# A change to a kernel

A Trainium2 kernel in Tile. Each change is traced through the code before it is run; then its result is given, and at the end why.

## The inputs

From the reference program:

~~~python
D_MODEL = 1024
BATCH = 1
SEQ = 256
DEPTH = 2
HY_WIDTH = 512
HY_SHORT = 3
HY_BANDS = 16
HY_EMB = 1 + 2 * HY_BANDS
HY_FILT = 64
HY_TARGET = 1e-2
HY_FAST_PCT = 0.3
HY_SLOW_PCT = 1.5
S5_WIDTH = 512
S5_GROUP = 16
S5_GROUPS = S5_WIDTH // S5_GROUP
S5_STATE = 64
SSD_WIDTH = 1024
SSD_HEADDIM = 64
SSD_HEADS = SSD_WIDTH // SSD_HEADDIM
SSD_GROUPS = 2
SSD_STATE = 128
SSD_CONV = 5
SSD_CHUNK = 128
FFN_HIDDEN = 2816
FFN_CONV = 3
N_BRANCH = 3
EPS = 1e-6
HY_IN = 3 * HY_WIDTH
SSD_BC = SSD_GROUPS * SSD_STATE
SSD_XBC = SSD_WIDTH + 2 * SSD_BC
GATE_COLS = N_BRANCH * D_MODEL
IN_COLS = HY_IN + S5_WIDTH + SSD_WIDTH + SSD_XBC + 2 * SSD_HEADS + GATE_COLS
IN_SPLITS = (HY_IN,
             HY_IN + S5_WIDTH,
             HY_IN + S5_WIDTH + SSD_WIDTH,
             HY_IN + S5_WIDTH + SSD_WIDTH + SSD_XBC,
             HY_IN + S5_WIDTH + SSD_WIDTH + SSD_XBC + 2 * SSD_HEADS)
kernel_name = 'hybrid_hyena_s5_ssd_encoder'
_first_inputs = setup_inputs
~~~

The reference program's inputs, by name, type and shape:

~~~text
x: float32 [1, 256, 1024]
norm_mix: float32 [2, 1024]
w_in: float32 [2, 1024, 7712]
hy_short_w: float32 [2, 3, 1536]
hy_short_b: float32 [2, 1536]
hy_w1: float32 [2, 33, 64]
hy_b1: float32 [2, 64]
hy_freq: float32 [2, 2, 64]
hy_w2: float32 [2, 64, 64]
hy_b2: float32 [2, 64]
hy_w3: float32 [2, 64, 1024]
hy_decay: float32 [2, 1024]
hy_bias: float32 [2, 512]
s5_a_re: float32 [2, 2, 32, 64]
s5_a_im: float32 [2, 2, 32, 64]
s5_log_dt: float32 [2, 2, 32]
s5_b_re: float32 [2, 2, 32, 64, 16]
s5_b_im: float32 [2, 2, 32, 64, 16]
s5_c_re: float32 [2, 2, 32, 16, 64]
s5_c_im: float32 [2, 2, 32, 16, 64]
s5_d: float32 [2, 512]
s5_w_glu: float32 [2, 512, 512]
s5_b_glu: float32 [2, 512]
ssd_conv_w: float32 [2, 5, 1536]
ssd_conv_b: float32 [2, 1536]
ssd_a_log: float32 [2, 2, 16]
ssd_dt_bias: float32 [2, 2, 16]
ssd_d: float32 [2, 16]
ssd_norm: float32 [2, 1024]
p_a: float32 [2, 512, 1024]
p_b: float32 [2, 512, 1024]
p_c: float32 [2, 1024, 1024]
w_out: float32 [2, 1024, 1024]
norm_ffn: float32 [2, 1024]
ffn_up: float32 [2, 1024, 5632]
ffn_conv_w: float32 [2, 3, 5632]
ffn_conv_b: float32 [2, 5632]
ffn_down: float32 [2, 2816, 1024]
norm_final: float32 [1024]
~~~

## The kernel

This version passes the check below. Parts that the changes do not touch are left out, as marked.

~~~python
import math
from contextlib import ExitStack
import numpy as np
import concourse.bass as bass
import concourse.tile as tile
from concourse import mybir
from concourse._compat import with_exitstack
F32 = mybir.dt.float32
F32R = mybir.dt.float32r
I32 = mybir.dt.int32
AF = mybir.ActivationFunctionType
ALU = mybir.AluOpType
PSUM = bass.MemoryType.PSUM
DRAM = bass.MemoryType.DRAM
P = 128
L = 256
D = 1024
KD = 8
HT = 4
XT = 12
FT = 22
EPS = 1e-6
PV = {}
_off = 0
for _name, _n in (("norm_mix", 8), ("hy_w", 36), ("hy_b", 12), ("hy_bias", 4), ("cv_w", 60), ("cv_b", 12),
                  ("ssd_d", 8), ("ssd_norm", 8), ("norm_ffn", 8), ("ff_w", 132), ("ff_b", 44), ("b_glu", 4)):
    PV[_name] = _off
    _off += _n
NPV = _off
CO = {}
# ... lines 31 to 33 left out
    _off += _n
NCO = _off
UNITS = {}
_off = 0
for _name, _n in (("xbc", 12), ("s5u", 4), ("hy", 12), ("z", 8), ("ga", 8), ("pa", 4), ("gc", 8), ("pc", 8),
                  ("glu", 2), ("gb", 8), ("pb", 4), ("wout", 8), ("up", 44), ("down", 22)):
    UNITS[_name] = _off
    _off += _n
NUNIT = _off
NFM = 33
RPRI = 20000
RU = 4
RF = 4
FO = ('xzzzzxehszzezeszbesebsbbxxxxehsxhsexhefshshhhhhhhmkcaacdddddldvdvd', 'xezbzesbebzsbsxeexqxxsxxhxhhhehsfzeszhezsshhhhhhmkdzdzadadldvdddv')
GW = ((1, 'a', 0),)
TB = 1
TBO = 0
PR = {'unit': 4000, 'split': 8000, 'hy_w': 8000, 'cv_w': 4000, 'ff_w': 4000, 'ssd': 1000, 'gen': 0, 'run': 20000}
SZ = ()
SX = (1,)
NRAW = 4
NHI = 3
NLO = 4
RSQRT = 1597463007.0
MAGIC = 12582912.0
TWO_PI = 2.0 * math.pi
PI_A = 6.28125
PI_B = 0.0019350051879882812
PI_C = TWO_PI - PI_A - PI_B
PI_F = 3.1415925
@with_exitstack
def encoder(ctx: ExitStack, tc: tile.TileContext, a: dict, out: bass.AP):
    nc = tc.nc
    NL = a["wts"].shape[0]
    pool = lambda name, bufs, **kw: ctx.enter_context(tc.tile_pool(name=name, bufs=bufs, **kw))
    cp = pool("cp", 1)
    wp = pool("wp", 3)
    hp = pool("hp", 1)
    fm = pool("fm", NFM)
    fw = pool("fw", 7)
    sb = pool("sb", 6)
    s5p = pool("s5p", 1)
    sp = pool("sp", 2)
    gp = pool("gp", 1)
    psm = pool("psm", 3, space=PSUM)
# ... lines 79 to 81 left out
    Q = {"S": nc.sync, "A": nc.scalar, "P": nc.gpsimd}
    KTQ, YQ, DKQ, UQ, WQ, RQ = (Q[c] for c in "PAPSSA")
    V, A, T, G = nc.vector, nc.scalar, nc.tensor, nc.gpsimd
    def fmt(name, dt=F32):
        return fm.tile([P, L], dt, tag="fm", name=name)
    def fwt(name, dt=F32):
        return fw.tile([P, 512], dt, tag="fw", name=name)
    def kdt(name):
        return sp.tile([P, 512], F32, tag="R", bufs=3, name=name)
    def sbt(name):
        return sb.tile([P, 512], F32, tag="sb", name=name)
    def s5t(name):
        return s5p.tile([P, L], F32, tag="s5t", bufs=7, name=name)
    def s5w(name):
        return s5p.tile([P, 512], F32, tag="s5w", bufs=5, name=name)
    def ax5(name):
        return ps5.tile([P, 512], F32, tag="p5", name=name)
    def aux(name):
        return psa.tile([P, 512], F32, tag="ax", name=name)
    def mmt(name):
        return psm.tile([P, 512], F32, tag="mm", name=name)
    TAGS = {"a": aux, "5": ax5, "m": mmt}
    def tt(o, x, y, op):
        V.tensor_tensor(out=o, in0=x, in1=y, op=op)
    def stt(o, x, s, y, op0, op1):
        V.scalar_tensor_tensor(out=o, in0=x, scalar=s, in1=y, op0=op0, op1=op1)
    def ts(o, x, s1, s2, op0, op1):
        V.tensor_scalar(out=o, in0=x, scalar1=s1, scalar2=s2, op0=op0, op1=op1)
    def act(o, x, f, **kw):
        A.activation(out=o, in_=x, func=f, **kw)
    MUL, ADD, SUB, MIN, MAX = ALU.mult, ALU.add, ALU.subtract, ALU.min, ALU.max
    cst = cp.tile([P, NCO], F32, name="cst")
    cc = lambda n, w: cst[:, CO[n]:CO[n] + w]
    ident, ones = cc("ident", 128), cc("ones", 128)
    triU, triL = cst[:, CO["tri"]:CO["tri"] + 128], cst[:, CO["tri"] + 128:CO["tri"] + 256]
    dft = cp.tile([P, 3, 512], F32, name="dft")
    pvt = cp.tile([P, NL * NPV], F32, name="pvt")
    xt = [[hp.tile([P, 512], F32, tag=f"xt{c}{hf}", name="xt") for hf in range(2)] for c in range(2)]
    nc.scalar.dma_start(out=cst, in_=a["consts"])
    x0 = [fmt("xg") for m in range(KD)]
    for m in range(KD):
        (nc.sync if m % 2 == 0 else nc.scalar).dma_start(out=x0[m], in_=a["xT"][:, m])
    for c in range(2):
        for hf in range(2):
            nc.scalar.dma_start(out=xt[c][hf], in_=a["xtok"][c, :, hf * 512:(hf + 1) * 512])
    nc.scalar.dma_start(out=pvt, in_=a["pvec"])
    def pv(l, n, i):
        c = l * NPV + PV[n] + i
        return pvt[:, c:c + 1]
    def whole(l, u):
        raw = wp.tile([P, 1024], F32, tag="raw", bufs=NRAW, name="raw")
        WQ.dma_start(out=raw, in_=a["wts"][l, u])
        return raw
    def mac_whole(ps, w, acts):
        for k, x in enumerate(acts):
            T.matmul(ps, lhsT=w[:, k * P:(k + 1) * P], rhs=x, start=k == 0, stop=k == len(acts) - 1)
    def unit(l, u):
        raw = whole(l, u)
        hi = wp.tile([P, 1024], F32R, tag="whi", bufs=NHI, name="whi")
        lo = wp.tile([P, 1024], F32R, tag="wlo", bufs=NLO, name="wlo")
        with tc.high_priority(offset=PR["unit"]):
            A.copy(out=hi, in_=raw)
            tt(lo, raw, hi.bitcast(F32), SUB)
        return hi, lo
    def mac(ps, w, ks, acts, first=True, last=True):
        hi, lo = w
        n = len(ks)
        for i, (k, (xh, xl_)) in enumerate(zip(ks, acts)):
            wh = hi[:, k * P:(k + 1) * P]
            T.matmul(ps, lhsT=wh, rhs=xh, start=first and i == 0, stop=False)
            T.matmul(ps, lhsT=wh, rhs=xl_, start=False, stop=False)
        for i, (k, (xh, xl_)) in enumerate(zip(ks, acts)):
            T.matmul(ps, lhsT=lo[:, k * P:(k + 1) * P], rhs=xh, start=False, stop=last and i == n - 1)
    def mac_tok(ps, w, ks, acts, first, last, apart=False):
        hi, lo = w
        n = len(ks)
        for cs in (((0,), (1,)) if apart else ((0, 1),)):
            for i, k in enumerate(ks):
                for c in cs:
                    for j in range(2):
                        T.matmul(ps[c], lhsT=acts[k][j][:, c * P:(c + 1) * P], rhs=hi[:, i * 512:(i + 1) * 512],
                                 start=first and i == 0 and j == 0, stop=False)
            for i, k in enumerate(ks):
                for c in cs:
                    T.matmul(ps[c], lhsT=acts[k][0][:, c * P:(c + 1) * P], rhs=lo[:, i * 512:(i + 1) * 512],
                             start=False, stop=last and i == n - 1)
    def tok_half(l, u0, hf, acts, ps):
        n = len(acts) // 2
        for j in range(n):
            mac_tok(ps, unit(l, u0 + hf * n + j), (2 * j, 2 * j + 1), acts, j == 0, j == n - 1, j == n - 1)
    def raw_group(l, us, acts, tiles):
        ps = [t_[:, :L] for t_ in tiles]
        split_ = isinstance(acts[0], tuple)
        ws = [unit(l, u) if split_ else whole(l, u) for u in us]
        for h_ in range(2):
            for p_, w in zip(ps, ws):
                ks = range(4 * h_, 4 * h_ + 4)
                if split_:
                    mac(p_, w, ks, acts[4 * h_:4 * h_ + 4], first=h_ == 0, last=h_ == 1)
                    continue
                for k in ks:
                    T.matmul(p_, lhsT=w[:, k * P:(k + 1) * P], rhs=acts[k], start=k == 0, stop=k == KD - 1)
        return ps
    def scaled(ps, rsb, name):
        o = fmt(name)
        with tc.high_priority(offset=0):
            tt(o, ps, rsb, MUL)
        return o
    def split(src, name, scale=None, hi=None, lo=None):
        with tc.high_priority(offset=PR["split"]):
            return split_(src, name, scale, hi, lo)
    def split_(src, name, scale=None, hi=None, lo=None):
        hi = fmt(name + "h", F32R) if hi is None else hi
        lo = fmt(name + "l", F32R) if lo is None else lo
        if scale is None:
            A.copy(out=hi, in_=src)
            tt(lo, src, hi.bitcast(F32), SUB)
        else:
            act(hi, src, AF.Copy, scale=scale)
            stt(lo, src, scale, hi.bitcast(F32), MUL, SUB)
        return hi, lo
    def small(name, shape=(P, 32)):
        return sp.tile(list(shape), F32, tag="sm", bufs=22, name=name)
    def pair2(name):
        return sp.tile([P, 2], F32, tag="nm", bufs=6, name=name)
    def newton(ms):
        rs, t_ = pair2("rs"), pair2("rt")
        ri = rs.bitcast(I32)
        ts(ri, ms.bitcast(I32), 1, None, ALU.logical_shift_right, ALU.bypass)
        ts(ri, ri, -1.0, RSQRT, MUL, ADD)
        for _ in range(3):
            tt(t_, rs, rs, MUL)
            stt(t_, t_, -0.5, ms, MUL, MUL)
            stt(rs, t_, 1.5, rs, ADD, MUL)
        return rs
    def rows(rs):
        pb = aux("rb")
        for c in range(2):
            T.matmul(pb[:, c * P:(c + 1) * P], lhsT=rs[:, c:c + 1].broadcast_to([P, P]), rhs=ident,
                     start=True, stop=True)
        return pb[:, 0:L]
    class Rms:
        def __init__(self, n, scale):
            self.ps, self.n, self.m, self.scale = aux("ssq"), n, 0, scale
        def add(self, t_):
            with tc.high_priority(offset=RPRI):
                sq = fmt("sq")
                act(sq, t_, AF.Square, scale=self.scale)
                k, n = self.m, self.n
# ... lines 231 to 240 left out
            self.m += 1
        def end(self):
            ms = pair2("ms")
            ts(ms, self.ps[:, 0:2], 1.0 / (P * self.n), EPS, MUL, ADD)
            return rows(newton(ms))
    class Norm:
        def __init__(self, g):
            self.g, self.ssq = g, sp.tile([P, 2, 2], F32, tag="ssq", bufs=2, name="ssq")
            self.xg, self.raw, self.tabs = [None] * KD, [None] * KD, None
        def gain(self, m):
            return cc("g0", 8)[:, m:m + 1] if self.g == (0, "norm_mix") else pv(*self.g, m)
        def square(self, c, hf):
            junk = fwt("junk")
            act(junk, xt[c][hf], AF.Square, accum_out=self.ssq[:, hf, c:c + 1])
        def tile_(self, n, t_, m):
            return hp.tile([P, L], F32 if n == "xg" else F32R, tag=f"{t_}{m}", name=n)
        def pair(self, m, src):
            mix = self.g[1] == "norm_mix"
            hi, lo = (self.tile_("xh", "hx", m), self.tile_("xo", "hl", m)) if mix else (fmt("xh", F32R), fmt("xo", F32R))
            self.raw[m] = (hi, lo)
            if src is None:
                x = self.xg[m] = x0[m]
                V.tensor_scalar_mul(x, x, self.gain(m))
                A.copy(out=hi, in_=x)
                tt(lo, x, hi.bitcast(F32), SUB)
                return
            act(hi, src, AF.Copy, scale=self.gain(m))
            stt(lo, src, self.gain(m), hi.bitcast(F32), MUL, SUB)
        def whole(self, m, src):
            x = self.xg[m] = fmt("xg") if self.g[1] == "norm_mix" else self.tile_("xg", "hx", m)
            act(x, src, AF.Copy, scale=self.gain(m))
        def cols(self):
            ms = pair2("ms")
            tt(ms, self.ssq[:, 0], self.ssq[:, 1], ADD)
            ts(ms, ms, 1.0 / D, EPS, MUL, ADD)
            return newton(ms)
    def residual(hf, ps, nm):
        with tc.high_priority(offset=RPRI):
            pt = [aux("xT") for _ in range(2)] if nm.g else None
            for c in range(2):
                x = xt[c][hf]
                tt(x, x, ps[c], ADD)
                if nm.g:
                    for i in range(4):
                        o = (i % 2) * L + c * P
                        T.transpose(pt[i // 2][:, o:o + P], x[:, i * P:(i + 1) * P], ident)
            for f in (nm.pair, nm.whole) if nm.g else ():
                for i in range(4):
                    f(4 * hf + i, pt[i // 2][:, (i % 2) * L:(i % 2 + 1) * L])
            for c in range(2):
                nm.square(c, hf)
    def norm(l, nm, dt=None):
        with tc.high_priority(offset=RPRI):
            rs = nm.cols()
            rb = rows(rs)
            rsb = fmt("rsb")
            A.copy(out=rsb, in_=rb)
            res = []
            for m in range(KD):
                h = fmt("hn") if dt is None else hp.tile([P, L], F32, tag=f"hh{m}", name="hn")
                tt(h, nm.xg[m], rsb, MUL)
                if dt is not None:
                    q = m % 4
                    T.matmul(dt[0][32 * q:32 * q + 32, 0:L], lhsT=dt[1][:, m], rhs=h, start=m < 4, stop=m >= 4)
                    res.append(h)
                    continue
                hi = hp.tile([P, L], F32R, tag=f"hh{m}", name="hh")
                lo = hp.tile([P, L], F32R, tag=f"hl{m}", name="hl")
                A.copy(out=hi, in_=h)
                tt(lo, h, hi.bitcast(F32), SUB)
                res.append((hi, lo))
            rsh = sp.tile([P, 2], F32, tag="rsh", bufs=1, name="rsh")
            if dt is not None:
                V.tensor_scalar_mul(rsh, rs, 0.5)
            return res, rsb, rsh
    def proj(l, u, h, name, alt=None):
        ps = (alt or mmt)(name)[:, :L]
        if isinstance(h[0], tuple):
            mac(ps, unit(l, u), range(KD), h)
        else:
            mac_whole(ps, whole(l, u), h)
        return ps
    def conv(ps, l, wn, bn, i, taps, nt, name):
        with tc.high_priority(offset=PR[wn]):
            return conv_(ps, l, wn, bn, i, taps, nt, name)
    def conv_(ps, l, wn, bn, i, taps, nt, name):
        o = fmt(name)
        half = taps // 2
        act(o, ps, AF.Identity, scale=pv(l, wn, half * nt + i), bias=pv(l, bn, i))
        for j in range(taps):
            s = j - half
            if s == 0:
                continue
            lo_, hi_ = max(0, -s), min(L, L - s)
            stt(o[:, lo_:hi_], ps[:, lo_ + s:hi_ + s], pv(l, wn, j * nt + i), o[:, lo_:hi_], MUL, ADD)
        return o
    def reduce_sin(o, y, shape, nm):
        k = fmt("rk")[:, 0:shape[1]]
        r = fmt("rr")[:, 0:shape[1]]
        ts(k, y, 1.0 / TWO_PI, MAGIC, MUL, ADD)
        ts(k, k, MAGIC, None, SUB, ALU.bypass)
        stt(r, k, -PI_A, y, MUL, ADD)
        stt(r, k, -PI_B, r, MUL, ADD)
        stt(r, k, -PI_C, r, MUL, ADD)
        ts(r, r, PI_F, -PI_F, MIN, MAX)
        if o is not None:
            act(o, r, AF.Sin)
        return r
    h2 = cp.tile([P, L], F32, name="h2")
    def features():
        hyf = cp.tile([P, 4], F32, name="hyf")
        nc.scalar.dma_start(out=hyf, in_=a["hyf"])
        zw = fwt("zw")[0:33, 0:L + P]
        nc.scalar.dma_start(out=zw, in_=a["zw"])
        w2 = fmt("w2")[:, 0:64]
        nc.scalar.dma_start(out=w2, in_=a["hy_w2"])
        ps = aux("f1")
        T.matmul(ps[:, :L], lhsT=zw[:, L:L + P], rhs=zw[:, 0:L], start=True, stop=True)
        y1 = fmt("y1")
        ts(y1, ps[:, :L], hyf[:, 0:1], hyf[:, 1:2], ADD, MUL)
        h1 = fmt("h1")
        reduce_sin(h1, y1, [P, L], "f")
        ps = aux("f2")
        for l in range(NL):
            T.matmul(ps[64 * l:64 * l + 64, :L], lhsT=w2[64 * l:64 * l + 64, :], rhs=h1[64 * l:64 * l + 64, :],
                     start=True, stop=True)
        y2 = fmt("y2")
        ts(y2, ps[:, :L], hyf[:, 2:3], hyf[:, 3:4], ADD, MUL)
        reduce_sin(h2, y2, [P, L], "f")
        nc.scalar.dma_start(out=dft, in_=a["dft"])
    def filter_loads(l):
        res = []
        for d in range(2):
            cols = slice(d * 512, (d + 1) * 512)
            w3 = fwt("w3")
            nc.scalar.dma_start(out=w3[64 * l:64 * l + 64], in_=a["hy_w3"][64 * l:64 * l + 64, cols])
            dec = fwt("dec")
            nc.scalar.dma_start(out=dec, in_=a["hy_decay"][l:l + 1, cols].broadcast_to([P, 512]))
            res.append((w3, dec))
        return res
    def hyena_filter(l, loads):
        hk = [[None, None], [None, None]]
        for d in range(2):
            w3, dec = loads[d]
            act(dec, dec, AF.Abs)
            for t in range(2):
                ex = fwt("ex")
                act(ex, dec, AF.Exp, scale=cst[:, CO["negt"] + t:CO["negt"] + t + 1])
                ps = aux("f3")
                T.matmul(ps, lhsT=h2[64 * l:64 * l + 64, t * P:(t + 1) * P], rhs=w3[64 * l:64 * l + 64],
                         start=True, stop=True)
                tt(ex, ps, ex, MUL)
                hk[t][d] = ex
        V.memset(hk[0][1][0:1, :], 0.0)
        asum = None
        for t in range(2):
            for d in range(2):
                ab = fwt("ab")
                act(ab, hk[t][d], AF.Abs)
                if asum is None:
                    asum = ab
                else:
                    tt(asum, asum, ab, ADD)
        ps = aux("ksum")
        for m in range(HT):
            T.matmul(ps[:, m:m + 1], lhsT=asum[:, m * P:(m + 1) * P], rhs=ones[:, 0:1], start=True, stop=True)
        rn = sp.tile([P, HT], F32, tag="rn", name="rn")
        V.reciprocal(out=rn, in_=ps[:, 0:HT])
        hs = []
        for t in range(2):
            hd = fwt("hd")
            tt(hd, hk[t][0], hk[t][1], SUB)
            tt(hk[t][0], hk[t][0], hk[t][1], ADD)
            hs.append((hk[t][0], hd))
        V.memset(hs[0][1][0:1, :], 0.0)
        wf = cst[:, CO["wf"]:CO["wf"] + 1]
        dk = dp.tile([P, 5, 512], F32, tag="dk", bufs=2, name="dk")
        K, kn = {}, {"r0": 0, "s0": 1, "n0": 2, "r1": 3, "s1": 4}
        def save(key):
            DKQ.dma_start(out=dk[:, kn[key]], in_=K[key])
        for key, n, f, which in (("r0", 0, 0, 0), ("ny", 1, 0, 0), ("r1", 0, 1, 0), ("s0", 2, 0, 1), ("s1", 2, 1, 1)):
            ps = aux("kf")
            for t in range(2):
                T.matmul(ps, lhsT=dft[:, n, t * 256 + f * P:t * 256 + (f + 1) * P], rhs=hs[t][which],
                         start=t == 0, stop=t == 1)
            if key == "ny":
                act(K["n0"][0:1], ps[0:1], AF.Copy, scale=1.0 / 512)
                save("n0")
                continue
            K[key] = fwt("K" + key)
            act(K[key], ps, AF.Copy, scale=wf if f == 0 else 2.0 / 512)
            save(key)
            if key == "r0":
                K["n0"] = fwt("Kn0")
                act(K["n0"], ps, AF.Copy, scale=wf)
        return dk, rn
    NG = 32
    s5a = cp.tile([P, 3, NL, NG], F32, name="s5a")
    nc.scalar.dma_start(out=s5a, in_=a["s5a"])
    bbt = [cp.tile([P, 2, 4, 33], F32, name=f"bbt{i}") for i in range(2)]
    for t_ in bbt:
        V.memset(t_, 0.0)
    def cmul(o_r, o_i, xr, xi, yr, yi, t, n):
        t1, t2, t3, t4 = t
        tt(t1, xr, yr, MUL)
        tt(t2, xi, yi, MUL)
        tt(t3, xr, yi, MUL)
        tt(t4, xi, yr, MUL)
        tt(o_r, t1, t2, SUB)
        tt(o_i, t3, t4, ADD)
    def s5_tables(l):
        are, aim, ldt = s5a[:, 0, l], s5a[:, 1, l], s5a[:, 2, l]
# ... lines 453 to 470 left out
        V.reciprocal(out=den, in_=den)
# ... lines 472 to 494 left out
        def powers(name, src):
            o = sp.tile([P, 3, NG, 8], F32, tag=name, bufs=1, name=name)
            v = src.rearrange("p r e g -> p r g e")
            im = s5t("im").rearrange("p (g e) -> p g e", e=8)
            for d, sl in ((im, 1), (o[:, 0], 0)):
                A.copy(out=d[0:64], in_=v[0:64, sl])
                A.copy(out=d[64:P], in_=v[64:P, sl, :, ::-1])
            tt(o[:, 1], o[:, 0], im, ADD)
            tt(o[:, 2], im, o[:, 0], SUB)
            return o
        fj = powers("fj", fp)
        zp = powers("zp", pw)
        rho = sp.tile([P, NG], F32, tag="rho", bufs=2, name="rho")
# ... lines 508 to 523 left out
        for b in range(4):
# ... lines 525 to 537 left out
            dph.append(dp.tile([P, 2, 8, 32], F32, tag=f"dph{b}", bufs=2, name="dph"))
            DKQ.dma_start(out=dph[b], in_=ph)
        return fj, zp, rho, dph
    def s5_gen(l, b, tabs):
        with tc.high_priority(offset=PR["gen"]):
            return s5_gen_(l, b, tabs)
    def s5_gen_(l, b, tabs):
# ... lines 545 to 549 left out
        bc = gp.tile([P, 4, 4, 16], F32, tag="bc", bufs=2, name="bc")
        nc.scalar.dma_start(out=bc, in_=a["s5bc"][l, b])
        bs = gp.tile([P, 2, 4, 16], F32, tag="bs", bufs=2, name="bs")
        tt(bs, bc[:, 0::2], bc[:, 1::2], ADD)
        dd = gp.tile([P, 16], F32, tag="dd", bufs=2, name="dd")
        nc.scalar.dma_start(out=dd, in_=a["s5dd"][l, b])
        Z = gp.tile([P, 2, 4, 9, 16], F32, tag="Z", bufs=2, name="Z")
# ... lines 557 to 563 left out
        t_ = v4("gt")
# ... lines 565 to 567 left out
        t_ = v4("gt")
# ... lines 569 to 585 left out
        t_ = v4("gt")
# ... lines 587 to 589 left out
        t_ = v4("gt")
# ... lines 591 to 606 left out
        drk = dp.tile([P, 144], F32, tag="drk", name="drk")
# ... lines 608 to 616 left out
        return pm, Z, kt, rt, ph
    def s5_run(l, b, gen, U, y):
        with tc.high_priority(offset=PR["run"]):
            return s5_run_(l, b, gen, U, y)
    def s5_run_(l, b, gen, U, y):
        pm, Z, kt, rt, ph = gen
        ps = ax5("S")
# ... lines 624 to 649 left out
        py = ax5("Y")
# ... lines 651 to 658 left out
        yc = s5w("yc")[0:32].rearrange("k (l q c) -> k l q c", l=8, q=4)
# ... lines 660 to 666 left out
    def gelu2(y):
        sq = s5t("gsq")
        act(sq, y, AF.Square, scale=math.sqrt(0.044715))
        stt(sq, sq, 1.0, y, ADD, MUL)
        act(sq, sq, AF.Tanh, scale=math.sqrt(2.0 / math.pi))
        stt(y, sq, 1.0, y, ADD, MUL)
        return y
    def mixers(l, nm):
        wdt = fmt("wdt").rearrange("p (k h) -> p k h", h=32)
        bcs = sp.tile([P, 2, 32], F32, tag="bcs", bufs=1, name="bcs")
        nc.scalar.dma_start(out=bcs, in_=a["ssd_ba"][l:l + 1].broadcast_to([P, 2, 32]))
        nc.scalar.dma_start(out=wdt, in_=a["wdt"][l])
        pd = aux("dtT")
        h, rsb, rsh = norm(l, nm, (pd, wdt))
        dtp = fmt("dtp")
        A.copy(out=dtp, in_=pd[:, 0:L])
        pd = aux("dtT")
# ... lines 684 to 686 left out
        xr = sp.tile([P, 2, 32], F32, tag="d_xr", bufs=1, name="xr")
        tt(xr, pd[:, 0:64].rearrange("p (c h) -> p c h", c=2), bcs[:, 0:1].broadcast_to([P, 2, 32]), ADD)
        tabs = nm.tabs or s5_tables(l)
        hs = h
        U = sp.tile([P, NG, 34], F32, tag="U", bufs=1, name="U")
        V.memset(U[:, :, 0:1], 0.0)
        V.memset(U[:, :, 33:34], 0.0)
        ups = raw_group(l, [UNITS["s5u"] + m for m in range(RU)], nm.raw if l else nm.xg, [t_("u") for t_ in (mmt, mmt, mmt, ax5)[:RU]])
        loads = filter_loads(l) if l else None
        for m in range(HT):
            if m < RU:
                u = scaled(ups[m], rsb, "u")
            else:
                ps = proj(l, UNITS["s5u"] + m, hs, "u")
                u = fmt("u")
                with tc.high_priority(offset=0):
                    A.copy(out=u, in_=ps)
            uv = u.rearrange("p (k j) -> p j k", j=8)
            ub = [s5w("ub")[0:32].rearrange("k (g j c) -> k g j c", g=4, j=8) for _ in range(2)]
            for hf in range(2):
                pj = ax5("uj")
# ... lines 708 to 719 left out
        dh = sp.tile([P, 8], F32, tag="dh", bufs=2, name="dh")
        nh = sp.tile([P, 8], F32, tag="nh", bufs=2, name="nh")
        cd = l * NPV + PV["ssd_d"]
        cn = l * NPV + PV["ssd_norm"]
        V.tensor_scalar_mul(dh, pvt[:, cd:cd + 8], 1.0 if l in SX else 0.5)
        V.tensor_scalar_mul(nh, pvt[:, cn:cn + 8], 1.0 if l in SZ else 0.5)
        g2, X2, BC, hy, ya, yb, xk, flt, gc = [], [None] * 8, [None] * 4, {}, [], [], [], [], []
        S, q = {}, 1.0 if l in SX else 0.25
        merged = [[[None] * 2 for _ in range(2)] for _ in range(2)]
        gen, gp_, gq = [], [], []
        sm = lambda n: sp.tile([P, 2, 32], F32, tag="d_" + n, bufs=1, name=n)
        e, z_, z2, q_, dt, av = (sm(n) for n in ("e", "z_", "z2", "q_", "dt", "av"))
        act(e, xr, AF.Abs)
        act(e, e, AF.Exp, scale=-1.0)
        ts(z2, e, 2.0, None, ADD, ALU.bypass)
        V.reciprocal(out=z2, in_=z2)
        tt(z_, e, z2, MUL)
        tt(z2, z_, z_, MUL)
        ts(q_, z2, 1.0 / 15, None, MUL, ALU.bypass)
        for k in (13, 11, 9, 7, 5, 3):
            stt(q_, q_, 1.0 / k, z2, ADD, MUL)
        stt(q_, q_, 1.0, z_, ADD, MUL)
        V.tensor_scalar_max(xr, xr, 0.0)
        stt(dt, q_, 2.0, xr, MUL, ADD)
        ea = small("ea")
        act(ea, bcs[:, 1], AF.Exp)
        stt(av, dt, -1.0, ea.unsqueeze(1).broadcast_to([P, 2, 32]), MUL, MUL)
        pc = aux("cs")
        for c in range(2):
            T.matmul(pc[0:32, 256 * c:256 * c + 256], lhsT=av[:, c], rhs=cst[:, CO["tri"]:CO["tri"] + 256],
                     start=True, stop=True)
        csr = fwt("csr")[0:32].rearrange("p (c d x) -> p c d x", c=2, d=2)
        A.copy(out=csr, in_=pc[0:32].rearrange("p (c d x) -> p c d x", c=2, d=2))
        drc = dp.tile([2, 16, 2, P], F32, tag="drc", name="drc")
        for d in range(2):
            nc.scalar.dma_start(out=drc[d], in_=csr[16 * d:16 * d + 16, :, d])
# ... lines 756 to 760 left out
        csn = sp.tile([P, 2, 2, 16], F32, tag="csn", bufs=1, name="csn")
        for d in range(2):
            act(csn[:, d], ptv[:, :, d, 16 * d:16 * d + 16], AF.Copy, scale=-1.0)
        ob = small("ob", (P, 2, 16))
        for c in range(2):
            T.matmul(pt[:, 128 + 16 * c:144 + 16 * c], lhsT=ones, rhs=av[:, c, 16 * c:16 * c + 16], start=True,
                     stop=True)
            tt(ob[:, c], pt[:, 128 + 16 * c:144 + 16 * c], csn[:, c, c], ADD)
        dsub = small("dsub", (P, 2, 16))
        tt(dsub, csn[:, 1], csn[:, 0], SUB)
        def z(m):
            ps = proj(l, UNITS["z"] + m, hs, "z")
            th = fmt("thz")
            if l in SZ:
                act(th, ps, AF.Silu)
            else:
                act(th, ps, AF.Tanh, scale=0.5)
                stt(th, th, 1.0, ps, ADD, MUL)
            szs.append(th)
        def s5(b):
            if b % 2 == 0:
                g2.append(sp.tile([P, L], F32, tag="yb5", bufs=4, name="yb"))
            s5_run(l, b, gen[b], U, g2[-1])
            if b % 2:
                gelu2(g2[-1])
        def xbc(i):
            ps = proj(l, UNITS["xbc"] + i, hs, "xbc")
            c = conv(ps, l, "cv_w", "cv_b", i, 5, XT, "cv")
            if l in SX:
                act(c, c, AF.Silu)
                return c
            th = fmt("th")
            act(th, c, AF.Tanh, scale=0.5)
            stt(c, th, 1.0, c, ADD, MUL)
            return c
        def scores():
            for g in range(2):
                Bt, Ct = BC[g], BC[2 + g]
                for c in range(2):
                    ps = aux("sc")
                    T.matmul(ps[:, :L], lhsT=Bt[:, c * P:(c + 1) * P], rhs=Ct, start=True, stop=True)
                    su = sp.tile([P, 3, P], F32, tag=f"su{g}{c}", bufs=1, name="su")
                    dg, of = ps[:, c * P:(c + 1) * P], ps[:, (1 - c) * P:(2 - c) * P]
                    stt(su[:, 0], dg, q, triU, MUL, MUL)
                    stt(su[:, 1], dg, q, triL, MUL, MUL)
                    act(su[:, 2], of, AF.Copy, scale=q)
                    S[g, c] = su
        def filt():
            if l == 0:
                features()
            flt.append(hyena_filter(l, loads or filter_loads(l)))
        def hyena(i):
            ps = proj(l, UNITS["hy"] + (i - 8 if i >= 8 else i if i >= 4 else i + 8), hs, "hy")
            hy[i] = conv(ps, l, "hy_w", "hy_b", i, 3, XT, "hc")
        def hymix():
            dk, rn = flt[0]
            for m in range(HT):
                tt(hy[4 + m], hy[8 + m], hy[4 + m], MUL)
            sT = []
            for t in range(2):
                ps = aux("sT")
                for m in range(HT):
                    T.transpose(ps[:, m * P:(m + 1) * P], hy[4 + m][:, t * P:(t + 1) * P], ident)
                s_ = fwt("sTs")
                A.copy(out=s_, in_=ps)
                sT.append(s_)
            Y = {}
            for f in range(2):
                pr, pi = aux("Sr"), aux("Si")
                for n, ps in ((0, pr), (1, pi)):
                    for t in range(2):
                        o = t * 256 + f * P
                        T.matmul(ps, lhsT=dft[:, n, o:o + P], rhs=sT[t], start=t == 0, stop=t == 1)
                K = {}
                for k, key in enumerate(("r", "s", "n")[:3 - f]):
                    K[f"{key}{f}"] = kdt("K")
                    DKQ.dma_start(out=K[f"{key}{f}"], in_=dk[:, 3 * f + k])
                K.setdefault("n1", K.get("r1"))
                yr, yi, t1 = fwt("Yr"), fwt("Yi"), fwt("Yt")
                tt(yr, pr, K[f"r{f}"], MUL)
                tt(t1, pi, K[f"s{f}"], MUL)
                tt(yr, yr, t1, SUB)
                t1 = fwt("Yt")
                tt(yi, pr, K[f"s{f}"], MUL)
                tt(t1, pi, K[f"n{f}"], MUL)
                tt(yi, yi, t1, ADD)
                Y[f], Y[2 + f] = yr, yi
            for m in range(HT):
                ps = aux("yh")
                for f in range(4):
                    T.matmul(ps[:, :L], lhsT=Y[f][:, m * P:(m + 1) * P],
                             rhs=dft[:, 2 * (f // 2), (f % 2) * 256:(f % 2) * 256 + 256], start=f == 0, stop=f == 3)
                act(hy[4 + m], hy[4 + m], AF.Copy, scale=pv(l, "hy_bias", m))
                stt(hy[4 + m], ps[:, :L], rn[:, m:m + 1], hy[4 + m], MUL, ADD)
                tt(hy[4 + m], hy[4 + m], hy[m], MUL)
                ya.append(split(hy[4 + m], "ya"))
        def xkeys():
            for c in range(2):
                row = []
                for hf in range(2):
                    ps = aux("xT")
                    for m in range(4):
                        T.transpose(ps[:, m * P:(m + 1) * P], X2[4 * hf + m][:, c * P:(c + 1) * P], ident)
                    xk_ = fwt("xk")
                    act(xk_, ps, AF.Copy, scale=1.0 if l in SX else 0.5)
                    row.append(xk_)
                xk.append(row)
        def gates(branch, hf):
            with tc.high_priority(offset=0):
                ps = [mmt("gt") for _ in range(2)]
                full = (l, branch, hf) in GW
                if full:
                    for j in range(4):
                        w = whole(l, UNITS["g" + branch] + 4 * hf + j)
                        for i in range(2):
                            for c in range(2):
                                T.matmul(ps[c], lhsT=h[2 * j + i][:, c * P:(c + 1) * P], rhs=w[:, i * 512:(i + 1) * 512],
                                         start=j == 0 and i == 0, stop=j == 3 and i == 1)
                else:
                    tok_half(l, UNITS["g" + branch], hf, nm.raw, ps)
                res = []
                for c in range(2):
                    res.append([fmt("thg") for _ in range(2)])
                    for q in range(2):
                        act(res[-1][q], ps[c][:, q * L:(q + 1) * L], AF.Tanh, scale=0.5 if full else rsh[:, c:c + 1])
                return res
        def merge(branch, acts, hf, th=None):
            th = th or gates(branch, hf)
            pp = [TAGS[t_]("pp") for t_ in {"a": "mm", "b": "mm", "c": ("mm", "55")[hf]}[branch]]
            tok_half(l, UNITS["p" + branch], hf, acts, pp)
            for c in range(2):
                for q in range(2):
                    t_ = th[c][q]
                    stt(t_, t_, 1.0, pp[c][:, q * L:(q + 1) * L], ADD, MUL)
                    if branch == "a":
                        merged[hf][c][q] = t_
                    else:
                        tt(merged[hf][c][q], merged[hf][c][q], t_, ADD)
        def ssd_pair(hp_):
            with tc.high_priority(offset=PR["ssd"]):
                ssd_pair_(hp_)
        def ssd_pair_(hp_):
# ... lines 903 to 905 left out
            for hd in heads:
                R.append(sp.tile([P, 512], F32, tag="R", bufs=3, name="R").rearrange("p (d c x) -> p d c x", d=2, c=2))
                RQ.dma_start(out=R[-1], in_=drc[:, hd:hd + 1].rearrange("d h c x -> h d c x").broadcast_to([P, 2, 2, P]))
            for c in range(2):
                Ms = []
                for hd, R_ in zip(heads, R):
                    M = sp.tile([P, L], F32, tag="M", bufs=3, name="M")
                    Ms.append(M)
                    dg, of = M[:, c * P:(c + 1) * P], M[:, (1 - c) * P:(2 - c) * P]
                    stt(dg, R_[:, 1, c], dsub[:, c, hd:hd + 1], R_[:, 0, c], ADD, MIN)
                    act(dg, dg, AF.Exp, bias=csn[:, 0, c, hd:hd + 1])
                    w_ = sp.tile([P, P], F32, tag="w_", bufs=3, name="w_")
                    act(w_, S[g, c][:, 1], AF.Copy, scale=dt[:, c, 16 + hd:17 + hd])
                    stt(w_, S[g, c][:, 0], dt[:, c, hd:hd + 1], w_, MUL, ADD)
                    tt(dg, w_, dg, MUL)
                    act(of, R_[:, c, 1 - c], AF.Exp, bias=ob[:, c, hd:hd + 1])
                    stt(of, of, dt[:, c, 16 * c + hd:16 * c + hd + 1], S[g, c][:, 2], MUL, MUL)
                for h2_, hd in enumerate(heads):
                    T.matmul(py[64 * h2_:64 * h2_ + 64, :L],
# ... lines 925 to 929 left out
        def glu():
            gg = [split(x, "gb", 0.5) for x in g2]
            bh = small("bh", (P, 4))
            cg = l * NPV + PV["b_glu"]
            V.tensor_scalar_mul(bh, pvt[:, cg:cg + 4], 0.5)
            for m in range(HT):
                if m % 2 == 0:
                    w = unit(l, UNITS["glu"] + m // 2)
                ps = mmt("glu")[:, :L]
                mac(ps, w, range(4 * (m % 2), 4 * (m % 2) + 4), gg)
                th = fmt("thb")
                act(th, ps, AF.Tanh, scale=0.5, bias=bh[:, m:m + 1])
                stt(th, th, 1.0, g2[m], ADD, MUL)
                yb.append(split(th, "yb", 0.25))
        fill = {
            "z": [lambda m=m: z(m) for m in range(8)],
            "b": [lambda m=m: BC.__setitem__(m, xbc(8 + m)) for m in range(4)] + [scores],
            "x": [lambda m=m: X2.__setitem__(m, xbc(m)) for m in range(8)],
            "k": [xkeys],
            "f": [filt],
            "h": [lambda i=i: hyena(i) for i in (8, 9, 10, 11, 4, 5, 6, 7, 0, 1, 2, 3)],
            "m": [hymix],
            "v": [lambda f=f: merge("b", yb, f, gq.pop(0) if gq else None) for f in range(2)],
            "a": [lambda f=f: merge("a", ya, f, gp_.pop(0) if gp_ else None) for f in range(2)],
            "p": [lambda f=f: gp_.append(gates("a", f)) for f in range(2)],
            "q": [lambda f=f: gq.append(gates("b", f)) for f in range(2)],
            "l": [glu],
            "c": [lambda f=f: gc.append(gates("c", f)) for f in range(2)],
            "e": [lambda b=b: gen.append(s5_gen(l, b, tabs)) for b in range(8)],
        }
        fill["s"] = [lambda b=b: s5(b) for b in range(8)]
        fill["d"] = [lambda p_=p_: ssd_pair(p_) for p_ in range(8)]
        for t_ in FO[l]:
            fill[t_].pop(0)()
            if t_ == "b" and len(fill[t_]) == 1:
                fill[t_].pop(0)()
        assert not any(v for k_, v in fill.items() if k_ not in "cpq")
        rm = Rms(8, 1.0 if l in SZ else 0.5)
        for x in X2:
            rm.add(x)
        while len(gc) < 2:
            gc.append(gates("c", len(gc)))
        rs = rm.end()
        yc = []
        for m in range(8):
            stt(X2[m], X2[m], nh[:, m:m + 1], rs, MUL, MUL)
            yc.append(split(X2[m], "yc"))
        for hf in range(2):
            merge("c", yc, hf, gc[hf])
        mg = []
        def merged_pairs(ms):
            for m in ms:
                if m % 2 == 0:
                    ps = aux("mT")
                hf, q, r = m // 4, m // 2 % 2, m % 2
                for c in range(2):
                    T.transpose(ps[:, r * L + c * P:r * L + (c + 1) * P], merged[hf][c][q][:, r * P:(r + 1) * P], ident)
                mg.append(split(ps[:, r * L:(r + 1) * L], "mg", 0.5))
        nm = Norm((l, "norm_ffn"))
        wo = [[mmt("wo"), mmt("wo")], [mmt("wo"), ax5("wo")]]
        merged_pairs(range(4))
        for h_ in range(2):
            for hf in range(2):
                for j in (2 * h_, 2 * h_ + 1):
                    if (h_, hf, j) == (0, 1, 1):
                        merged_pairs(range(4, 8))
                    mac_tok(wo[hf], unit(l, UNITS["wout"] + 4 * hf + j), (2 * j, 2 * j + 1), mg, j == 0, j == 3, j == 3)
                if h_:
                    residual(hf, wo[hf], nm)
        return nm
    def ffn_up(l, nm):
        h, rsb, _ = norm(l, nm)
        acts = []
        wide = {}
        VAL = [TAGS[c] for c in "55a"]
        def hi_slot(m):
            if m < 4:
                return sp.tile([P, L], F32R, tag="yb5", bufs=4, name="ach")
            if m < 7:
                return sp.tile([P, L], F32R, tag="M", bufs=3, name="ach")
            if m < 13:
                k, n, tag, bufs, w = (m - 7) // 2, (m - 7) % 2, "R", 3, 512
            elif m < 17:
                k, n, tag, bufs, w = 9, m - 13, "U", 1, 1024
            else:
                return None
            if k not in wide:
                wide[k] = sp.tile([P, w], F32R, tag=tag, bufs=bufs, name="ach")
            return wide[k][:, n * L:(n + 1) * L]
        ups = raw_group(l, [UNITS["up"] + u for u in range(RF)], nm.raw, [(mmt, ax5)[u % 2]("up") for u in range(RF)])
        for m in range(FT):
            r = 2 * m < RF
            ps = scaled(ups[2 * m], rsb, "up") if r else proj(l, UNITS["up"] + 2 * m, h, "up")
            gt = conv(ps, l, "ff_w", "ff_b", m, 3, 2 * FT, "fg")
            act(gt, gt, AF.Silu)
            ps = scaled(ups[2 * m + 1], rsb, "up") if r else proj(l, UNITS["up"] + 2 * m + 1, h, "up", VAL[m % len(VAL)])
            vl = conv(ps, l, "ff_w", "ff_b", FT + m, 3, 2 * FT, "fv")
            tt(gt, gt, vl, MUL)
            acts.append(split(gt, "ac", hi=hi_slot(m)))
        return acts
    def ffn_down(l, acts):
        nm = Norm((l + 1, "norm_mix") if l + 1 < NL else None)
        if TB and nm.g:
            with tc.high_priority(offset=TBO):
                nm.tabs = s5_tables(l + 1)
        for hf in range(2):
            ps = [mmt("dn"), mmt("dn") if hf == 0 else ax5("dn")]
            tok_half(l, UNITS["down"], hf, acts, ps)
            residual(hf, ps, nm)
        return nm
    nm = Norm((0, "norm_mix"))
    with tc.high_priority(offset=RPRI):
        for m in range(KD):
            nm.pair(m, None)
        for c in range(2):
            for hf in range(2):
                nm.square(c, hf)
    for l in range(NL):
        nm = mixers(l, nm)
        acts = ffn_up(l, nm)
        nm = ffn_down(l, acts)
    with tc.high_priority(offset=RPRI):
        gf = [fwt("gf") for _ in range(2)]
        for hf in range(2):
            nc.scalar.dma_start(out=gf[hf], in_=a["nf"][:, hf * 512:(hf + 1) * 512].broadcast_to([P, 512]))
        os_ = {}
        for hf in range(2):
            for c in range(2):
                os_[hf, c] = fwt("o")
                (V if hf == 0 else G).tensor_tensor(out=os_[hf, c], in0=xt[c][hf], in1=gf[hf], op=MUL)
        rs = nm.cols()
        for (hf, c), o in os_.items():
            if hf == c:
                act(o, o, AF.Copy, scale=rs[:, c:c + 1])
            else:
                V.tensor_scalar_mul(o, o, rs[:, c:c + 1])
            (nc.scalar if hf == c else nc.sync).dma_start(out=out[c, :, hf * 512:(hf + 1) * 512], in_=o)
def _constants():
    f64 = np.float64
# ... lines 1069 to 1076 left out
    tri = np.triu(np.ones((128, 128)))
    two = lambda m: m.reshape(2, 128, -1).transpose(1, 0, 2).reshape(128, -1)
    negt = -(np.arange(L, dtype=np.float32) / np.float32(L - 1)).reshape(2, 128).T
    wf = np.full((128, 1), 2 / 512.0)
    wf[0] = 1 / 512.0
    sgn = np.repeat([1.0, -1.0], 64)[:, None]
    c = np.concatenate([np.eye(128), np.ones((128, 128)), tri, tri.T, negt, wf, sgn, np.tile(np.eye(32), (4, 1))], 1).astype(np.float32)
# ... lines 1084 to 1089 left out
def _pack(w):
    k, m = w.shape
    return w.reshape(k // P, P, m // P, P).transpose(2, 1, 0, 3)
def _rows(w):
    return w.reshape(-1, 2, P, 2, 512).transpose(3, 0, 2, 1, 4)
def _layout(i):
    NL = i["w_in"].shape[0]
    c, dft, zT = _constants()
    col = lambda v: v.reshape(-1, P).T
    pvs = []
    for l in range(NL):
        taps = lambda w: np.concatenate([col(w[j]) for j in range(w.shape[0])], 1)
        parts = [col(i["norm_mix"][l]), taps(i["hy_short_w"][l]), col(i["hy_short_b"][l]), col(i["hy_bias"][l]),
                 taps(i["ssd_conv_w"][l]), col(i["ssd_conv_b"][l]), col(np.repeat(i["ssd_d"][l], 64)),
                 col(i["ssd_norm"][l]), col(i["norm_ffn"][l]), taps(i["ffn_conv_w"][l]), col(i["ffn_conv_b"][l]),
                 col(i["s5_b_glu"][l])]
        pvs.append(np.concatenate(parts, 1))
    wts = np.empty((NL, NUNIT, P, 1024), np.float32)
    wdt = np.empty((NL, P, KD, 32), np.float32)
    for l in range(NL):
        w = i["w_in"][l]
        hy, su, z, xb, dt, ga = np.split(w, np.cumsum([1536, 512, 1024, 1536, 32]), axis=1)
        def put(name, arr):
            arr = arr.reshape(-1, P, 1024)
            n = arr.shape[0]
            wts[l, UNITS[name]:UNITS[name] + n] = arr.reshape(n, P, 1024)
        put("xbc", _pack(xb))
        wdt[l] = dt.reshape(KD, P, 32).transpose(1, 0, 2)
        put("s5u", _pack(su))
        put("hy", _pack(np.concatenate([hy[:, 1024:], hy[:, 512:1024], hy[:, :512]], 1)))
        put("z", _pack(z))
        put("ga", _rows(ga[:, :D]))
        put("gb", _rows(ga[:, D:2 * D]))
        put("gc", _rows(ga[:, 2 * D:]))
        pair = lambda w_: _pack(w_).reshape(-1, 2, P, 512).transpose(0, 2, 1, 3)
        put("pa", _rows(i["p_a"][l]))
# ... lines 1126 to 1142 left out
    bc = np.stack([bt(i["s5_b_re"]), bt(i["s5_b_im"]), ct(i["s5_c_re"]), ct(i["s5_c_im"])], 0)
    bc = bc.transpose(1, 3, 2, 0, 4, 5)
    dd = np.zeros((NL, 8, 4, 32, 16), np.float32)
# ... lines 1146 to 1156 left out
def kernel(**inputs):
# ... lines 1158 to 1164 left out
    for name, v in ins.items():
        arrays[f"in_{name}_dram"] = v
        aps[name] = nc.dram_tensor(f"in_{name}_dram", v.shape, _mybir.dt.from_np(v.dtype), kind="ExternalInput").ap()
    o = nc.dram_tensor("out_0_dram", (2, P, D), F32, kind="ExternalOutput").ap()
# ... lines 1169 to 1174 left out
~~~

## The check

Each version is built for the chip and then run in the instruction-level simulator with its race detector on. The run must end, and the outputs must be finite and agree with the reference within bounds. A version can fail by a data race, a semaphore race, a deadlock, NaN or inf, wrong values, a read of memory that it has not written, or a refusal by the build. The simulator fills memory that was never written with NaN and refuses most reads of bytes that still belong to an earlier tile. Tile gives a tile its slot at its first write; tiles of one tag take their slots in the order in which the code first writes them, while other ready work may be reordered; a deadlock over slots is found when the kernel is built.

## Change 1, to the kernel above

~~~diff
--- before.py
+++ after.py
@@ -40,15 +40,19 @@
     UNITS[_name] = _off
     _off += _n
 NUNIT = _off
-NFM = 33
+NFM = 32
 RPRI = 20000
 RU = 4
 RF = 4
 FO = ('xzzzzxehszzezeszbesebsbbxxxxehsxhsexhefshshhhhhhhmkcaacdddddldvdvd', 'xezbzesbebzsbsxeexqxxsxxhxhhhehsfzeszhezsshhhhhhmkdzdzadadldvdddv')
 GW = ((1, 'a', 0),)
+SPL = ()
+WARM = 0
+EG = 0
+EM = 0
 TB = 1
 TBO = 0
-PR = {'unit': 4000, 'split': 8000, 'hy_w': 8000, 'cv_w': 4000, 'ff_w': 4000, 'ssd': 1000, 'gen': 0, 'run': 20000}
+PR = {'unit': 4000, 'split': 8000, 'hy_w': 8000, 'cv_w': 4000, 'ff_w': 4000, 'ssd': 1000, 'gen': 0, 'scaled': 2000, 'run': 20000}
 SZ = ()
 SX = (1,)
 NRAW = 4
@@ -118,6 +122,11 @@
     pvt = cp.tile([P, NL * NPV], F32, name="pvt")
     xt = [[hp.tile([P, 512], F32, tag=f"xt{c}{hf}", name="xt") for hf in range(2)] for c in range(2)]
     nc.scalar.dma_start(out=cst, in_=a["consts"])
+    if WARM:
+        wz, wq = sbt("wz"), mmt("warm")
+        V.memset(wz, 0.0)
+        for _ in range(WARM):
+            T.matmul(wq[:, 0:L], lhsT=wz[:, 0:P], rhs=wz[:, 0:L], start=True, stop=True)
     x0 = [fmt("xg") for m in range(KD)]
     for m in range(KD):
         (nc.sync if m % 2 == 0 else nc.scalar).dma_start(out=x0[m], in_=a["xT"][:, m])
@@ -247,6 +256,7 @@
         def __init__(self, g):
             self.g, self.ssq = g, sp.tile([P, 2, 2], F32, tag="ssq", bufs=2, name="ssq")
             self.xg, self.raw, self.tabs = [None] * KD, [None] * KD, None
+            self.gen = []
         def gain(self, m):
             return cc("g0", 8)[:, m:m + 1] if self.g == (0, "norm_mix") else pv(*self.g, m)
         def square(self, c, hf):
@@ -293,7 +303,7 @@
         with tc.high_priority(offset=RPRI):
             rs = nm.cols()
             rb = rows(rs)
-            rsb = fmt("rsb")
+            rsb = sp.tile([P, L], F32, tag="rsb", bufs=1, name="rsb") if dt is not None else fmt("rsb")
             A.copy(out=rsb, in_=rb)
             res = []
             for m in range(KD):
@@ -726,7 +736,7 @@
         g2, X2, BC, hy, ya, yb, xk, flt, gc = [], [None] * 8, [None] * 4, {}, [], [], [], [], []
         S, q = {}, 1.0 if l in SX else 0.25
         merged = [[[None] * 2 for _ in range(2)] for _ in range(2)]
-        gen, gp_, gq = [], [], []
+        gen, gp_, gq = list(nm.gen), [], []
         sm = lambda n: sp.tile([P, 2, 32], F32, tag="d_" + n, bufs=1, name=n)
         e, z_, z2, q_, dt, av = (sm(n) for n in ("e", "z_", "z2", "q_", "dt", "av"))
         act(e, xr, AF.Abs)
@@ -768,8 +778,16 @@
             tt(ob[:, c], pt[:, 128 + 16 * c:144 + 16 * c], csn[:, c, c], ADD)
         dsub = small("dsub", (P, 2, 16))
         tt(dsub, csn[:, 1], csn[:, 0], SUB)
+        def mix(kind, i, u, name):
+            if (l, kind, i) not in SPL:
+                return proj(l, u, hs, name)
+            ps = proj(l, u, nm.raw, name)
+            o = fmt(name)
+            with tc.high_priority(offset=PR["scaled"]):
+                tt(o, ps, rsb, MUL)
+            return o
         def z(m):
-            ps = proj(l, UNITS["z"] + m, hs, "z")
+            ps = mix("z", m, UNITS["z"] + m, "z")
             th = fmt("thz")
             if l in SZ:
                 act(th, ps, AF.Silu)
@@ -784,7 +802,7 @@
             if b % 2:
                 gelu2(g2[-1])
         def xbc(i):
-            ps = proj(l, UNITS["xbc"] + i, hs, "xbc")
+            ps = mix("x", i, UNITS["xbc"] + i, "xbc")
             c = conv(ps, l, "cv_w", "cv_b", i, 5, XT, "cv")
             if l in SX:
                 act(c, c, AF.Silu)
@@ -810,7 +828,7 @@
                 features()
             flt.append(hyena_filter(l, loads or filter_loads(l)))
         def hyena(i):
-            ps = proj(l, UNITS["hy"] + (i - 8 if i >= 8 else i if i >= 4 else i + 8), hs, "hy")
+            ps = mix("h", i, UNITS["hy"] + (i - 8 if i >= 8 else i if i >= 4 else i + 8), "hy")
             hy[i] = conv(ps, l, "hy_w", "hy_b", i, 3, XT, "hc")
         def hymix():
             dk, rn = flt[0]
@@ -955,7 +973,7 @@
             "q": [lambda f=f: gq.append(gates("b", f)) for f in range(2)],
             "l": [glu],
             "c": [lambda f=f: gc.append(gates("c", f)) for f in range(2)],
-            "e": [lambda b=b: gen.append(s5_gen(l, b, tabs)) for b in range(8)],
+            "e": [lambda b=b: gen.append(s5_gen(l, b, tabs)) for b in range(len(nm.gen), 8)],
         }
         fill["s"] = [lambda b=b: s5(b) for b in range(8)]
         fill["d"] = [lambda p_=p_: ssd_pair(p_) for p_ in range(8)]
@@ -974,8 +992,6 @@
         for m in range(8):
             stt(X2[m], X2[m], nh[:, m:m + 1], rs, MUL, MUL)
             yc.append(split(X2[m], "yc"))
-        for hf in range(2):
-            merge("c", yc, hf, gc[hf])
         mg = []
         def merged_pairs(ms):
             for m in ms:
@@ -986,8 +1002,13 @@
                     T.transpose(ps[:, r * L + c * P:r * L + (c + 1) * P], merged[hf][c][q][:, r * P:(r + 1) * P], ident)
                 mg.append(split(ps[:, r * L:(r + 1) * L], "mg", 0.5))
         nm = Norm((l, "norm_ffn"))
+        merge("c", yc, 0, gc[0])
+        if EM:
+            merged_pairs(range(4))
+        merge("c", yc, 1, gc[1])
+        if not EM:
+            merged_pairs(range(4))
         wo = [[mmt("wo"), mmt("wo")], [mmt("wo"), ax5("wo")]]
-        merged_pairs(range(4))
         for h_ in range(2):
             for hf in range(2):
                 for j in (2 * h_, 2 * h_ + 1):
@@ -1027,16 +1048,25 @@
             tt(gt, gt, vl, MUL)
             acts.append(split(gt, "ac", hi=hi_slot(m)))
         return acts
-    def ffn_down(l, acts):
+    def ffn_down(l, acts, os_):
         nm = Norm((l + 1, "norm_mix") if l + 1 < NL else None)
+        if not nm.g:
+            gf = [s5w("gf") for _ in range(2)]
+            for hf in range(2):
+                nc.scalar.dma_start(out=gf[hf], in_=a["nf"][:, hf * 512:(hf + 1) * 512].broadcast_to([P, 512]))
         if TB and nm.g:
             with tc.high_priority(offset=TBO):
                 nm.tabs = s5_tables(l + 1)
+                nm.gen = [s5_gen(l + 1, b, nm.tabs) for b in range(EG)]
         for hf in range(2):
             ps = [mmt("dn"), mmt("dn") if hf == 0 else ax5("dn")]
             tok_half(l, UNITS["down"], hf, acts, ps)
             residual(hf, ps, nm)
+            for c in range(0 if nm.g else 2):
+                os_[hf, c] = sbt("o")
+                tt(os_[hf, c], xt[c][hf], gf[hf], MUL)
         return nm
+    os_ = {}
     nm = Norm((0, "norm_mix"))
     with tc.high_priority(offset=RPRI):
         for m in range(KD):
@@ -1047,16 +1077,8 @@
     for l in range(NL):
         nm = mixers(l, nm)
         acts = ffn_up(l, nm)
-        nm = ffn_down(l, acts)
+        nm = ffn_down(l, acts, os_)
     with tc.high_priority(offset=RPRI):
-        gf = [fwt("gf") for _ in range(2)]
-        for hf in range(2):
-            nc.scalar.dma_start(out=gf[hf], in_=a["nf"][:, hf * 512:(hf + 1) * 512].broadcast_to([P, 512]))
-        os_ = {}
-        for hf in range(2):
-            for c in range(2):
-                os_[hf, c] = fwt("o")
-                (V if hf == 0 else G).tensor_tensor(out=os_[hf, c], in0=xt[c][hf], in1=gf[hf], op=MUL)
         rs = nm.cols()
         for (hf, c), o in os_.items():
             if hf == c:
~~~

### Trace

1. Hunks in order.
- `NFM` 33 to 32: tag "fm" loses one [128,256] fp32 slot (1 KiB per partition).
- New constants `SPL=()`, `WARM=0`, `EG=0`, `EM=0`, `PR['scaled']`.
- `if WARM:` block: `sbt`, `mmt`, memset, matmuls.
- `Norm.gen = []`.
- `rsb` moves to `sp` tag "rsb", bufs=1, when `dt is not None`.
- `gen = list(nm.gen)`.
- `mix()` wraps `proj` in `z`, `xbc`, `hyena`.
- `fill["e"]` runs over `range(len(nm.gen), 8)`.
- The two `merge("c", ...)` calls move below `nm = Norm(...)`; `merged_pairs(range(4))` moves above the `wo` tile calls.
- `ffn_down` gains `gf` (tag "s5w", bufs=5), `nm.gen`, and `os_` (tag "sb", bufs=6) with a VectorE multiply.
- The tail loses `gf`, `os_` on tag "fw" and the GpSimd multiplies.

2. Dead branches. `WARM=0` emits nothing. `SPL=()` makes `(l, kind, i) not in SPL` always true, so `mix` returns `proj(l, u, hs, name)`, the old call with the same names. `EG=0` gives `nm.gen = []`, so `gen` starts empty and "e" has 8 entries, b=0..7. The first `Norm((0,"norm_mix"))` also has `gen = []` from `__init__`. The instruction stream here is unchanged.

3. Order of merge and transposes. Old: merge c0, merge c1, `Norm`, `wo` calls, `merged_pairs(range(4))`. New with `EM=0`: `Norm`, merge c0, merge c1, `merged_pairs(range(4))`, `wo` calls. `Norm.__init__` only calls `sp.tile(tag="ssq")`, first written in `residual`; the `wo` tiles are first written in `mac_tok`. Slots come at first write, so the emitted instructions and first-write order are identical. `merge` does read the name `nm`: only inside `gates`, via `nm.raw`. Is it reached with the rebound `nm`, whose `raw` is all None? `th = th or gates(branch, hf)` receives `gc[hf]`, a non-empty list filled before, at the latest by `while len(gc) < 2`, which precedes the rebinding. `gates` is not called again.

4. `rsb` with one slot. Only `mixers` passes `dt`. Writer: `A.copy(out=rsb, in_=rb)`. Readers: eight `tt(h, nm.xg[m], rsb, MUL)` and `scaled(ups[m], rsb, "u")` for m=0..3. Layer 1's copy waits for the release of layer 0's tile, whose last reader is layer 0's fourth `scaled`, none of which depend on layer 1. `ffn_up` keeps `fmt("rsb")`. No cycle on this tag.

5. SBUF space. "fm" gives up 1024 bytes, "rsb" takes 1024 bytes: net zero. "s5w" tiles are [128,512] fp32 already, so `gf` adds nothing. Tag "sb" is 6 × 2048 = 12288 bytes per partition. Was it in use before? No printed line of the old kernel calls `sbt`; its callers, if any, lie in `s5_tables`, `s5_gen_`, `s5_run_`, which are left out. If the tag was unused, the change adds 12 KiB; the total cannot be formed from the printed lines. The helper and pool stand in the passing code beside `s5t` and `s5w`, which are called.

6. Does "fm" at 32 slots still hold its peak? The 1 KiB saved by moving `rsb` only helps at the start of `mixers`, since `rsb` is released after the fourth `scaled`. Peaks elsewhere need counting.
`ffn_up`: each `split(gt,"ac",hi=hi_slot(m))` keeps a lo in "fm", and for m≥17 also a hi. All stay live until `ffn_down` hf=1. At m=21: lo for m=0..20 is 21, hi for m=17..20 is 4, total 25. Add `gt`, `vl`: 27; `vl` is released at `tt(gt, gt, vl, MUL)`, then hi and lo: 28. `rsb`, `hn` and `nm.raw` (16 "fm" tiles for norm_ffn) are released after `raw_group` and the four `scaled`; at that start the count is 16 + `rsb` + one `hn` or `up`, under 32.
`ffn_down` layer 0: 27 acts tiles live. `residual(0)`: `nm.pair` uses `hp` tiles for norm_mix; `nm.whole` uses `fmt("xg")` four times: 31. hf=1 matmuls then release acts pair by pair, before `residual(1)` needs four more. 31 ≤ 32, provided `s5_tables(l+1)` keeps at most one "fm" tile; its returns `fj`, `zp`, `rho`, `dph` are in `sp` and `dp`, the rest is left out.

7. "fm" inside `mixers`, layer 0, string `...hhhhhhhmkcaacdddddldvdvd`. The counts of z, x, h: `szs` 8 tiles (kept until `ssd_pair`), `X2` 8, `BC` 4 (released after `scores`), `hy` 12. At the last "h": 8 + 8 + 12 = 28, one conv output among them. In `hymix`, `tt(hy[4+m], hy[8+m], ...)` frees 4: 24. Each m then adds 2 (`ya`) and frees `hy[m]`, `hy[4+m]`: transient 25, end 24. "k" uses "fw". "c": 4 `thg`: 28. "a": gates need 4: 32; they stay as `merged[0]`. Second "a": four more `thg` while `ya` (8) is still needed by this merge's `tok_half`: that would be 36, above the old 33. This disagrees with the passing constant and is resolved next.

8. Correction. Counting the string `xzzzzxehszzezeszbesebsbbxxxxehsxhsexhefshshhhhhhhmkcaacdddddldvdvd`: all z, x, b precede "m", so 16 + 8 `ya` + 4 + 4 = 32 stands before the second "a". In `merge`, `pp` matmuls read only `ya` and weights; `th` is read after them by `stt(t_, t_, 1.0, pp...)`. The second `thg` writes can wait: `tok_half` for `pp` releases `ya` first. That needs PSUM: gates hold 2 "mm" slots, `pp` wants 2, bufs=3. `mac_tok` for j=0 writes `ps[0]` and `ps[1]` interleaved, so `pp[1]` needs a gate tile freed, meaning two `thg` written: 34. This still exceeds 33, so some counted tile is not in "fm" as assumed. `szs` is appended to in `z` but never defined in a printed line; its handling, and the in-place use of `X2`, lie in left-out lines (925–929). Also `x0`, `wdt`, `dtp` are released early. The peak cannot be fixed from the printed lines; the count shows only that this stretch is tight and that one slot fewer may matter.

9. New tail, layer 1 (`nm.g` is None). `gf[0]`, `gf[1]`: DMA from the ACT queue, same dtype, broadcast source, 2 of 5 "s5w" slots; earlier "s5w" tiles finished in `mixers`. hf=0: `residual` writes `xt[0][0]`, `xt[1][0]`, then `os_[0,0]`, `os_[0,1]` read them with `gf[0]`. hf=1 likewise. Four live of six slots. Each `xt[c][hf]` is final after its `tt(x, x, ps[c], ADD)`, which precedes the read. Operands are SBUF fp32 from partition 0, one quadrant start. `nm.square` reads the same `xt` on ScalarE: read against read in SBUF. For layer 0, `range(0)` emits nothing and `gf` is never named. The tail's `os_.items()` has the same four keys; scaling and stores are unchanged. The removed block carried no manual waits.

10. Weighing. Values are unchanged, and every new read has a printed writer. No fault is certain. The riskiest change is `NFM = 32`: the printed count closes `ffn_down` at 31 with `x = self.xg[m] = fmt("xg")`, but the `mixers` peak stays open, where a shortfall would be a deadlock found at build. Second is SBUF growth from tag "sb". With no fault shown by a printed line, the forecast is a pass, with deadlock the main alternative.

Verdict before the run: it passes the check (chance of passing: 57 in 100).

### Result

The version deadlocked.

~~~text
DeadlockException: Deadlock detected!
Tile bc_7481 (needed by I-7482, InstDMACopy from kernel.py::561) is waiting for a slot of tag 'bc' (without tag= or offset=, a tile's tag is its name) of pool 'gp' (bufs=2); all of that tag's slots are held by bc_7210, bc_7332.
Tile dd_7485 (needed by I-7486, InstDMACopy from kernel.py::565) is waiting for a slot of tag 'dd' (without tag= or offset=, a tile's tag is its name) of pool 'gp' (bufs=2); all of that tag's slots are held by dd_7214, dd_7336.
Tile glu_3362 (needed by I-3363, InstMatmult from kernel.py::160) is waiting for a slot of tag 'mm' of pool 'psm' (bufs=3); all of that tag's slots are held by glu_3296, glu_3316, glu_3342.
Tile thb_3309 (needed by I-3310, InstActivation from kernel.py::115) is waiting for a slot of tag 'fm' of pool 'fm' (bufs=32); all of that tag's slots are held by cv_1636, cv_1656, cv_1676, cv_1696, cv_1862, cv_2032, cv_757, cv_833, gbh_3272, gbh_3276, gbh_3280, gbh_3284, gbl_3273, gbl_3277, gbl_3281, gbl_3285, thg_2699, thg_2700, thg_2703, thg_2704, thg_2781, thg_2782, thg_2785, thg_2786, thg_2905, thg_2906, thg_2909, thg_2910, thg_3029, thg_3030, thg_3033, thg_3034.
Tile whi_3469 (needed by I-3471, InstTensorCopy from kernel.py::152) is waiting for a slot of tag 'whi' (without tag= or offset=, a tile's tag is its name) of pool 'wp' (bufs=3); all of that tag's slots are held by whi_3338, whi_3433, whi_3451.
Tile raw_3606 (needed by I-3607, InstDMACopy from kernel.py::142) is waiting for a slot of tag 'raw' (without tag= or offset=, a tile's tag is its name) of pool 'wp' (bufs=4); all of that tag's slots are held by raw_3467, raw_3485, raw_3513, raw_3531.
If the tiles on a line above must be live at the same time, raise bufs= for their tag or give some of them another tag.
  line 1191, in kernel: with _tile.TileContext(nc, schedule_with_timeline_sim=True) as tc:
~~~

## Trying a fix

`NFM = 32` sets it off. The `fm` line lists 8 `cv` (X2), 16 `thg` and 8 `gbh`/`gbl`: 32, so the first `thb` has no slot. Three `glu` PSUM tiles fill `mm`; the fourth group cannot run, so no `gb` pair is released. A 33rd slot lets `thb` free one. `rsb` is dead here; its move buys nothing. The other lines wait behind this. The same slip stands at `yc`: 16 `thg`, 14 `yc`, the last X2 and its two halves make 33. A repair that keeps `NFM = 32` should lower both peaks, preferably without SBUF. `thb` and the `yb` highs fit the seven `s5t` slots, whose printed users precede `glu`; four `yc` highs fit `yb5`, free after `glu`. The `yb` move also eases the `b` gates.

~~~diff
--- before.py
+++ after.py
@@ -956,8 +956,8 @@
                 ps = mmt("glu")[:, :L]
                 mac(ps, w, range(4 * (m % 2), 4 * (m % 2) + 4), gg)
-                th = fmt("thb")
+                th = s5t("thb")
                 act(th, ps, AF.Tanh, scale=0.5, bias=bh[:, m:m + 1])
                 stt(th, th, 1.0, g2[m], ADD, MUL)
-                yb.append(split(th, "yb", 0.25))
+                yb.append(split(th, "yb", 0.25, hi=s5p.tile([P, L], F32R, tag="s5t", bufs=7, name="ybh")))
         fill = {
             "z": [lambda m=m: z(m) for m in range(8)],
@@ -992,5 +992,5 @@
         for m in range(8):
             stt(X2[m], X2[m], nh[:, m:m + 1], rs, MUL, MUL)
-            yc.append(split(X2[m], "yc"))
+            yc.append(split(X2[m], "yc", hi=sp.tile([P, L], F32R, tag="yb5", bufs=4, name="ych") if m < 4 else None))
         mg = []
         def merged_pairs(ms):
~~~

The first `thb` can now be written, which frees a `mm` slot for the fourth `glu` group and then the eight `gb` tiles. The `s5t` peak is at most 7 of 7. With `b` gates `fm` holds 8 + 16 + 4 + 4 = 32, and the `yc` stretch peaks at 29. No SBUF is added. A risk is left-out `fm` use in `s5_tables` during `ffn_down`, counted at 31. A pass is more likely than not. Chance of passing: 74 in 100.

The patched version passed the check.

The run confirms that the `glu` cycle is gone and that no other fault shows; the patched version was not run on a chip. The patch cures the fault without restoring `NFM = 33`, the other place to mend. The `yb` and `yc` hunks were not tested alone. The message does not reach `yc`, so "The same slip stands at `yc`" is a count and not a shown cycle: matmuls of the second `merge("c", ...)`, on the `p5` tiles, might release early `yc` pairs. The count of the `s5t` slots also rests on printed lines only; left-out lines may use that tag. "whose printed users precede `glu`" is false: layer 1's `im` follows layer 0's `glu` and may now wait for it. Later `yb5` writers may wait for `yc`.

## Why change 1 failed

A tile needs a free slot of its tag at its first write; the message and the code both show this. A consumer that must write such a tile before it can free PSUM, while its own inputs and tiles needed later hold every slot of the tag and the inputs' last readers need that PSUM, closes a cycle. In the passing kernel the 33rd slot protected these lines. The cycle lies in the code, not in the checker.

On a chip. The build stops while the instructions are being ordered, so no program exists and nothing reaches a chip.

The trace in hindsight. No step visited `glu`. Steps 7 and 8 walked the string only to the second "a", got 34, and gave up: "The peak cannot be fixed from the printed lines". Step 8's "meaning two `thg` written: 34" does follow from its 32. The gates hold two of three "mm" slots, so `pp[0]` can take the third and its matmuls can finish before `pp[1]` has a slot. One `thg` can then be used up, but in branch "a" it stays as `merged`, so this alone does not bring the count to 33. Counting `szs` as "8 tiles (kept until `ssd_pair`)" may be too high, since `ssd_pair` work can run early; the lines that use `szs` are left out.

A lower bound without `szs` was available in printed lines: the tiles that live past `glu`, plus its inputs, plus the one `thb` that must be written first.

Step 10's "No fault is certain" was therefore false. Its 31 covers `ffn_down` only, and the higher count lay in `mixers`, which it left open. Step 6 rightly saw that moving `rsb` helps only early. The second suspicion, SBUF growth from tag "sb", also stands in the patched version, which passed, and was no fault.

To carry over. When a change lowers `bufs` of a shared tag, count the tiles that are certainly live at every stage of the order string to its end. Include any tile that must be written to free a PSUM slot before the inputs of that stage can be released.
